# A change to a kernel

A Trainium2 kernel in raw Bass. Each change is traced through the code before it is run; then its result is given, and at the end why.

## The inputs

From the reference program:

~~~python
D_MODEL = 1024
BATCH = 1
SEQ = 512
DEPTH = 2
CTX_LEN = 256
GRID_W = 64
HEAD_DIM = 64
ROPE_BASE = 10000.0
EPS = 1e-6
NEG_INF = -1e30
GDN_HEADS = D_MODEL // 128
GDN_DIM = 64
GDN_CHUNK = 64
SHORT_CONV = 3
DIFF_HEADS = D_MODEL // 256
DIFF_DIM = 64
DIFF_VDIM = 2 * DIFF_DIM
Q_BLOCK = 128
SWA_HEADS = D_MODEL // 128
SWA_KV_HEADS = 2
SWA_GROUP = SWA_HEADS // SWA_KV_HEADS
SWA_WINDOW = 128
SWA_BLOCK = 128
HY_CH = D_MODEL // 2
HY_ORDER = 2
HY_BANDS = 16
HY_EMB = 1 + 2 * HY_BANDS
HY_HID = 64
HY_MIN_DECAY = math.log(1e-2) / 1.5
HY_MAX_DECAY = math.log(1e-2) / 0.3
D_FF = ((8 * D_MODEL // 3 + 127) // 128) * 128
FFN_CONV = 3
N_MOD = 6
AB_SPLITS = (3 * GDN_HEADS * GDN_DIM, GDN_HEADS * GDN_DIM, 2 * GDN_HEADS, 2 * GDN_HEADS,
             DIFF_HEADS * 2 * DIFF_DIM, DIFF_HEADS * 2 * DIFF_DIM, DIFF_HEADS * DIFF_VDIM)
AB_OUT = GDN_HEADS * GDN_DIM + DIFF_HEADS * DIFF_VDIM
CD_OUT = SWA_HEADS * HEAD_DIM + HY_CH
~~~

The reference program's inputs, by name, type and shape:

~~~text
x: float32 [1, 512, 1024]
c: float32 [1, 1024]
ctx: float32 [1, 256, 1024]
c_ctx: float32 [1024]
w_mod: float32 [2, 1024, 6144]
b_mod: float32 [2, 6144]
norm_g: float32 [2, 4, 1024]
ffn_w_up: float32 [2, 1024, 5632]
ffn_conv: float32 [2, 3, 5632]
ffn_w_down: float32 [2, 2816, 1024]
ab_w_in: float32 [1, 1024, 3616]
ab_w_out: float32 [1, 1024, 1024]
gdn_conv: float32 [1, 3, 1536]
gdn_a_log: float32 [1, 2, 8]
gdn_dt_bias: float32 [1, 2, 8]
gdn_norm_g: float32 [1, 64]
diff_lambda: float32 [1, 4, 64]
diff_norm_g: float32 [1, 128]
cd_w_in: float32 [1, 1024, 2304]
cd_w_out: float32 [1, 1024, 1024]
swa_sink: float32 [1, 8]
hy_conv: float32 [1, 3, 1536]
hy_w1: float32 [1, 33, 64]
hy_b1: float32 [1, 64]
hy_w2: float32 [1, 64, 64]
hy_b2: float32 [1, 64]
hy_w3: float32 [1, 64, 2048]
hy_freq: float32 [1, 2, 64]
hy_bias: float32 [1, 2, 512]
~~~

## The kernel

This version passes the check below. Parts that the changes do not touch are left out, as marked.

~~~python
import math
from contextlib import ExitStack
import numpy as np
import concourse.bass as bass
from concourse import mybir
F32 = mybir.dt.float32
ALU = mybir.AluOpType
ACT = mybir.ActivationFunctionType
AX = mybir.AxisListType
D = 1024
KT = D // 128
N_X, N_Z = 512, 256
N_ALL = N_X + N_Z
TX, TZ = N_X // 128, N_Z // 128
TT = TX + TZ
D_FF = 2816
FT = D_FF // 128
EPS = 1e-6
HEAD = 64
# ... lines 20 to 23 left out
CX, CZ = N_X // CHUNK, N_Z // CHUNK
# ... lines 25 to 64 left out
    both = lambda a: np.tile(a, (2, 1))
    two = lambda fwd, bwd: both(np.concatenate([fwd, bwd], axis=1))
# ... lines 67 to 102 left out
class Core:
    def __init__(self, nc, a, ctx):
        self.nc, self.a, self.ctx = nc, a, ctx
        self.at = 0
        self.mem = ctx.enter_context(nc.sbuf_tensor("mem", [128, 53200], F32))
        self.ps = ctx.enter_context(nc.psum_tensor("banks", [128, 8, 512], F32))
# ... lines 109 to 117 left out
        self.stat = self.room(256)
# ... lines 119 to 138 left out
    def issue(self, sp, stage, freed, ahead=RING, earlier=None):
        lo, hi = self.range_of[stage]
        for n in range(self.issued, min(hi + ahead, len(self.loads))):
            if n - RING >= lo:
                sp.wait_ge(*freed(n - RING - lo))
            elif earlier:
# ... lines 145 to 166 left out
    def link(ins):
        count[0] += 1
        ins.then_inc(sem, 1)
        eng.wait_ge(sem, count[0])
# ... lines 171 to 179 left out
    def sem(name):
        c.spent.append(c.nc.alloc_semaphore(f"{name}_{n}"))
        return c.spent[-1]
# ... lines 183 to 197 left out
class Modulation:
    LOADS = 6 * 4
    def __init__(self, c, l):
        self.c, self.l = c, l
        o = c.arena_size - 3072
        self.mod, self.bias = c.arena[:, o:o + 1536], c.arena[:, o + 1536:o + 3072]
        self.gain = c.small[:, 0:512]
        self.weights = c.arena[:, o - 2048:o].rearrange("p (k n) -> p k n", k=2)
    def load_biases(self, eng, came):
        a, l = self.c.a, self.l
        for g in range(4):
            for r in range(2):
                p = slice(32 * g + r, 32 * g + r + 1)
                eng.dma_start(self.bias[p, :].rearrange("p (i n) -> p i n", i=6),
                              a["b_mod"][l:l + 1, :].rearrange("a (i g n) -> a i g n", i=6, g=4)[:, :, g, :])\
                    .then_inc(came, 16)
    def load_gains(self, eng, came):
        a, l = self.c.a, self.l
        for g in range(4):
            for r in range(2):
                p = slice(32 * g + r, 32 * g + r + 1)
# ... lines 219 to 231 left out
    def drain(self, i, bank):
        c = self.c
        for g in range(4):
            p = slice(32 * g, 32 * g + 2)
            last = c.nc.vector.tensor_tensor(self.mod[p, 256 * i:256 * i + 256], c.ps[p, bank, 0:256],
                                             self.bias[p, 256 * i:256 * i + 256], ALU.add)
# ... lines 238 to 248 left out
        both = chunks(w)
# ... lines 250 to 267 left out
def project_features(c, name, n_tiles, dst, kind, z=N_Z, taps=None, cols=256, ahead=RING):
    nc = c.nc
    st, sem = stage(c)
    lo, _ = c.range_of[name]
    ht = ht_view(c)
    per = cols // 128
# ... lines 274 to 278 left out
    with st, nc.Block() as block:
        product, drained, done, last_out = sem("product"), sem("drained"), sem("done"), sem("last_out")
        rotated, dve_chain = sem("rotated"), sem("dve_chain")
# ... lines 282 to 312 left out
        def _(act):
# ... lines 314 to 316 left out
            for n in range(n_tiles):
                act.wait_ge(product, n + 1)
                px, pz = c.ps[:, 2 * (n % slots), :], c.ps[:, 2 * (n % slots) + 1, 0:z]
                if kind == "rope":
                    if n >= 2:
                        act.wait_ge(done, n - 1)
                    nc.scalar.activation(raw[:, n % 2, :], px, ACT.Copy).then_inc(drained, 1)
                elif conv:
                    nc.scalar.activation(dst[:, n, 0:N_X], px, ACT.Identity, scale=taps(1, n)).then_inc(drained, 1)
                else:
                    nc.scalar.activation(dst[:, n, 0:N_X], px, ACT.Silu if kind == "silu" else ACT.Copy)\
                        .then_inc(drained, 1)
                if z:
                    if conv:
                        nc.scalar.activation(dst[:, n, N_X:N_X + z], pz, ACT.Identity,
                                             scale=taps(1, n)).then_inc(drained, 1)
                    else:
                        nc.scalar.activation(dst[:, n, N_X:N_X + z], pz, ACT.Silu if kind == "silu" else ACT.Copy)\
# ... lines 335 to 340 left out
        def _(dve):
            link = chain(dve, dve_chain)
            for n in range(n_tiles):
# ... lines 344 to 346 left out
                    dve.wait_ge(rotated, n + 1)
                    link(nc.vector.tensor_tensor(turned_sin[:, n % 2, :], c.ps[:, 6 + n % 2, :], c.tab["sin"], ALU.mult))
                    nc.vector.tensor_tensor(dst[:, n, 0:N_X], turned_cos[:, n % 2, :], turned_sin[:, n % 2, :],
                                            ALU.add).then_inc(done, 1)
                elif conv:
                    dve.wait_ge(drained, per_tile * (n + 1))
                    convolve(c, link, dst[:, n, :], c.ps[:, 2 * (n % slots), :], c.ps[:, 2 * (n % slots) + 1, :], z,
                             lambda t: taps(t, n)).then_inc(done, 1)
def convolve(c, link, y, px, pz, z, tap):
    v = c.nc.vector
    parts = [(y[:, 0:N_X], px, N_X)] + ([(y[:, N_X:N_X + z], pz, z)] if z else [])
    for out, src, n in parts:
        step = v.scalar_tensor_tensor(out[:, 1:n], src[:, 0:n - 1], tap(0), out[:, 1:n], ALU.mult, ALU.add)
        if n == parts[-1][2]:
            link(step)
    for out, src, n in parts:
        step = v.scalar_tensor_tensor(out[:, 0:n - 1], src[:, 1:n], tap(2), out[:, 0:n - 1], ALU.mult, ALU.add)
    return step
def outc(c):
    return c.arena[:, 0:KT * N_ALL].rearrange("p (k t) -> p k t", k=KT)
def diff_buffers(c):
    o = KT * N_ALL
    qk = c.arena[:, o:o + 8 * N_ALL].rearrange("p (k t) -> p k t", k=8)
    v = c.arena[:, o + 8 * N_ALL:o + 8 * N_ALL + TT * 512].rearrange("p (t e) -> p t e", t=TT)
    return qk, v, o + 8 * N_ALL + TT * 512
def diff_attention(c):
    nc = c.nc
    st, sem = stage(c)
    qk, v, o = diff_buffers(c)
    out = outc(c)
    prob = c.arena[:, o:o + 6 * N_ALL].rearrange("p (b s m) -> p b s m", b=3, s=2)
    o += 6 * N_ALL
# ... lines 379 to 385 stand in the diff
    n_units = len(units)
# ... lines 387 to 439 stand in the diff
                    pe.wait_ge(written, h - 1)
                for t in range(TT):
                    last = nc.tensor.transpose(flat[:, (h % 2) * 1024 + t * 128:(h % 2) * 1024 + (t + 1) * 128],
                                               by_unit[:, h * TT + t, :], c.tab["ident"])
                last.then_inc(back, 1)
        @block.scalar
        def _(act):
# ... lines 447 to 480 stand in the diff
                                     scale=c.stat[:, 204:205]).then_inc(written, 1)
        @block.vector
        def _(dve):
# ... lines 484 to 513 stand in the diff
                                        .to_broadcast([128, TT, 128]), ALU.mult).then_inc(normed, 1)
def gdn_buffers(c):
    o = KT * N_ALL
    qkv = c.arena[:, o:o + 12 * N_ALL].rearrange("p (k t) -> p k t", k=12)
    gate = c.arena[:, o + 12 * N_ALL:o + 16 * N_ALL].rearrange("p (k t) -> p k t", k=4)
    return qkv, gate, o + 16 * N_ALL
SMALL = ("g", "beta", "gc", "exp_gc", "exp_tail", "exp_last", "beta_exp_gc", "work")
def small(c, name):
    i = SMALL.index(name)
    return c.small[:, 96 * i:96 * i + 96]
def chunk_of(step, direction):
    if step < CZ:
        return N_X + CHUNK * (step if direction == 0 else CZ - 1 - step)
    return CHUNK * (step - CZ if direction == 0 else CX - 1 - (step - CZ))
def head_norm(c, buf, tiles, n_sum, extra, finish, sq, root):
    nc = c.nc
    st, sem = stage(c)
    sq, root = (ap.rearrange("p (b t) -> p b t", t=N_ALL) for ap in (sq, root))
    flat = c.ps.rearrange("p b n -> p (b n)")
    with st, nc.Block() as block:
        squared, summed, logged, rooted, dve_chain = \
            (sem(n) for n in ("squared", "summed", "logged", "rooted", "dve_chain"))
        @block.tensor
        def _(pe):
            for n in range(len(tiles)):
                pe.wait_ge(squared, n + 1)
                if n >= 4:
                    pe.wait_ge(logged, n - 3)
                s = (n % 4) * 2
                nc.tensor.matmul(c.ps[:, s, :], c.tab["heads"], sq[:, n % 2, 0:N_X], start=True, stop=True)
                nc.tensor.matmul(c.ps[:, s + 1, 0:N_Z], c.tab["heads"], sq[:, n % 2, N_X:N_ALL],
                                 start=True, stop=True).then_inc(summed, 1)
        @block.scalar
        def _(act):
            def square(n):
                if n < len(tiles):
                    if n >= 2:
                        act.wait_ge(summed, n - 1)
                    nc.scalar.activation(sq[:, n % 2, :], buf[:, tiles[n], :], ACT.Square).then_inc(squared, 1)
            square(0)
            for n in range(len(tiles)):
                square(n + 1)
                act.wait_ge(summed, n + 1)
                nc.scalar.activation(root[:, n, :], flat[:, (n % 4) * 1024:(n % 4) * 1024 + N_ALL],
                                     ACT.Ln, bias=EPS, scale=1.0 / n_sum).then_inc(logged, 1)
            for n in range(len(tiles)):
                act.wait_ge(logged, n + 1)
                nc.scalar.activation(root[:, n, :], root[:, n, :], ACT.Exp, bias=extra(n),
                                     scale=-0.5).then_inc(rooted, 1)
        @block.vector
        def _(dve):
            link = chain(dve, dve_chain)
            for n in range(len(tiles)):
                dve.wait_ge(rooted, n + 1)
# ... lines 568 to 579 left out
def chunk_products(c):
    nc = c.nc
    st, sem = stage(c)
# ... lines 583 to 585 left out
    bank = lambda g, what: c.ps[:, 4 * (g % 2) + what, :]
    groups = N_ALL // 128
    q_and_k = qkv.rearrange("p (u k) t -> p k u t", u=3)[:, :, 0:2]
    def place(copy, g, what, cross):
        for chunk in range(2):
            hh = 1 - chunk if cross else chunk
            t = slice(128 * g + 64 * chunk, 128 * g + 64 * chunk + 64)
            src = bank(g, what)[64 * chunk:64 * chunk + 64, :].rearrange("p (v h e) -> p v h e", v=4, h=2)[:, :, hh]
            last = copy((k_rows, v)[what][64 * hh:64 * hh + 64, :, t], src)
        return last
    with st, nc.Block() as block:
        turned, multiplied, dve_drained, act_drained = (sem(n) for n in ("turned", "multiplied", "dve_drained", "act_drained"))
        @block.tensor
        def _(pe):
            for g in range(groups):
# ... lines 601 to 606 left out
                last.then_inc(turned, 1)
                for half in range(2):
                    t = slice(128 * g + 64 * half, 128 * g + 64 * half + 64)
                    for p in range(4):
                        for hh in range(2):
                            pa = slice(64 * hh, 64 * hh + 64)
# ... lines 613 to 617 left out
        def _(act):
            for g in range(groups):
                act.wait_ge(turned, g + 1)
                copy = lambda dst, src: nc.scalar.activation(dst, src, ACT.Copy)
                place(copy, g, 0, False)
                place(copy, g, 1, False).then_inc(act_drained, 1)
        @block.vector
        def _(dve):
            for g in range(groups):
                dve.wait_ge(act_drained, g + 1)
                place(nc.vector.tensor_copy, g, 0, True)
                place(nc.vector.tensor_copy, g, 1, True)
                dve.wait_ge(multiplied, g + 1)
                for half in range(2):
                    t = slice(128 * g + 64 * half, 128 * g + 64 * half + 64)
# ... lines 633 to 638 left out
class DeltaBuffers:
    def __init__(self, c):
        qkv, _, o = gdn_buffers(c)
        x, z = (ap.rearrange("p t d -> p (t d)") for ap in (c.x, c.z))
        cut = lambda ap, at: [ap[:, i:i + 512] for i in range(at, ap.shape[1] - 511, 512)]
        pool = cut(c.arena, o + 4 * N_ALL) + cut(c.ring, 4 * N_ALL) + [c.tab["cos"], c.tab["sin"]] + idle_tables(c)
        pool += cut(x, 0) + cut(z, 0)
        take = lambda n: [pool.pop() for _ in range(n)]
        self.q, self.k, self.v = (qkv[:, 4 * i:4 * i + 4, :] for i in range(3))
        self.kd, self.Y, self.S, self.T, self.X, self.D = (take(2) for _ in range(6))
        self.A, self.E, self.qd = (take(4) for _ in range(3))
        self.g_tri, self.kept, self.r, self.k_tail = take(4)
        self.v_new = self.r
def delta_rule(c):
    nc = c.nc
    st, sem = stage(c)
# ... lines 655 to 668 left out
    halves = (slice(0, 64), slice(64, 128))
    NL = len(LEVELS)
    PE_STEPS, DVE_STEPS = 2 + 2 * NL, 2 + 3 * NL
    first = lambda s: s < CZ // 2 or CZ <= s < CZ + CX // 2
    GR, LEVEL, REC, OUT = 0, (1, 2), (3, 4), 5
    blocks = [(p, pa, slice(64 * p, 64 * p + 64)) for p in range(4) for pa in halves]
    both = [(pa, slice(64 * n, 64 * n + 64)) for n in range(8) for pa in halves]
    pair = lambda b: (2 * b, 2 * b + 1) if 0 <= b < STEPS // 2 else None
    with st, nc.Block() as block:
# ... lines 678 to 681 left out
        qk_ready, inverse, out_ps, out_added = (sem(n) for n in ("qk_ready", "inverse", "out_ps", "out_added"))
        level_ps, level_sb, less_eye, of_four = ([sem(f"{n}{i}") for i in range(2)]
                                                 for n in ("level_ps", "level_sb", "less_eye", "of_four"))
        state, v_ready, kept = (sem(n) for n in ("state", "v_ready", "kept"))
# ... lines 686 to 688 left out
        def _(pe):
# ... lines 690 to 696 left out
            def products(i, lhs, rhs):
                for pa, fr in both:
                    last = mm(c.ps[pa, LEVEL[i], fr], lhs[pa, fr], rhs[pa, fr], start=True, stop=True)
                last.then_inc(level_ps[i], 1)
            def square(s):
                pe.wait_ge(level_sb[s % 2], DVE_STEPS * (s // 2) + 1)
                products(s % 2, m.X[s % 2], m.T[s % 2])
# ... lines 704 to 710 left out
            def correction(s, n):
                pe.wait_ge(level_sb[s % 2], DVE_STEPS * (s // 2) + 4 + 3 * n)
                products(s % 2, m.X[s % 2], m.T[s % 2])
# ... lines 714 to 721 left out
            def new_values(s):
                pe.wait_ge(inverse, s + 1)
# ... lines 724 to 801 left out
        def _(act):
            f = nc.scalar.activation
            def row_decay(s):
# ... lines 805 to 807 left out
                f(m.qd[s % 4], c.ps[:, GR, :], ACT.Exp).then_inc(decays_q, 1)
            def decay(s):
                f(m.E[s % 4], m.E[s % 4], ACT.Abs).then_inc(abs_done, 1)
                act.wait_ge(abs_done, s + 1)
                f(m.E[s % 4], m.E[s % 4], ACT.Exp, scale=-1.0).then_inc(decays, 1)
            def inverse_of_four(s):
                act.wait_ge(level_ps[s % 2], PE_STEPS * (s // 2) + 2)
                f(m.D[s % 2], c.ps[:, LEVEL[s % 2], :], ACT.Copy).then_inc(of_four[s % 2], 1)
            def values(s):
                for r in range(2):
                    act.wait_ge(v_ps[r], s + 1)
                f(m.v_new.rearrange("p (u n) -> p u n", u=2), c.ps[:, REC[0]:REC[1] + 1, 0:256], ACT.Copy).then_inc(v_ready, 1)
            def keep_output(s):
                if first(s):
                    act.wait_ge(out_ps, s + 1)
                    for r in range(2):
                        last = f(chunk(out, s, r), pairs(half(c.ps[:, OUT, :], r)), ACT.Copy)
                    last.then_inc(out_added, 1)
            for b in range(-2, STEPS // 2):
                now, ahead, later = pair(b), pair(b + 1), pair(b + 2)
                if now:
                    values(now[0])
# ... lines 830 to 837 left out
                if now:
                    values(now[1])
# ... lines 840 to 844 left out
        def _(pool):
# ... lines 846 to 856 left out
            def below_four(s):
# ... lines 858 to 860 left out
                tt(four(m.X[s % 2]), four(m.A[s % 4]), mask(0), ALU.mult).then_inc(n_ready, 1)
            def from_eye(s):
                pool.wait_ge(n_ready, s + 1)
                if s >= 2:
                    pool.wait_ge(inverse, s - 1)
                tt(eight(m.D[s % 2]), eye, eight(m.X[s % 2]), ALU.subtract).then_inc(less_eye[s % 2], 1)
# ... lines 867 to 883 left out
            def scale_inverse(s):
# ... lines 885 to 888 left out
                tt(eight(m.Y[s % 2]), eight(m.D[s % 2]), rows("beta", s), ALU.mult).then_inc(inverse, 1)
# ... lines 890 to 894 left out
            def keep_state(s):
                pool.wait_ge(state, s + 1)
                tt(eight(m.kept), eight(m.S[s % 2]), rows("exp_last", s), ALU.mult).then_inc(kept, 1)
# ... lines 898 to 930 left out
        def _(dve):
# ... lines 932 to 941 left out
            def turn_four(s):
                dve.wait_ge(n_ready, s + 1)
                v.transpose(m.T[s % 2], m.X[s % 2]).then_inc(level_sb[s % 2], 1)
# ... lines 945 to 947 left out
            def turn_inverse_of_four(s):
                dve.wait_ge(of_four[s % 2], s // 2 + 1)
                v.transpose(m.X[s % 2], m.D[s % 2]).then_inc(level_sb[s % 2], 1)
# ... lines 951 to 957 left out
            def turn(s, n):
                dve.wait_ge(level_sb[s % 2], DVE_STEPS * (s // 2) + 5 + 3 * n)
                v.transpose(m.X[s % 2], m.D[s % 2]).then_inc(level_sb[s % 2], 1)
# ... lines 961 to 965 left out
            def states(s):
                for r in range(2):
                    dve.wait_ge(state_ps[r], s + 1)
                dve.wait_ge(kept, s + 1)
# ... lines 970 to 972 left out
                v.tensor_tensor(by_bank(m.S[(s + 1) % 2]), by_bank(m.kept), c.ps[:, REC[0]:REC[1] + 1, 0:256],
# ... lines 974 to 1045 left out
    st, sem = stage(c)
# ... lines 1047 to 1068 left out
def mix_and_up(c, l, z, name, src):
    nc, a = c.nc, c.a
    st, sem = stage(c)
    tiles = list(range(TT if z else TX))
    last_pair = len(tiles) - 2
    units = [(j, t) for p in tiles[::2] for j in range(4) for t in (p, p + 1)]
# ... lines 1075 to 1083 left out
    junk, wide_junk = c.arena[:, o + 4 * D:o + 4 * D + 256], c.small[:, 0:D]
    rstd, norm_rstd = c.stat[:, 0:TT], c.stat[:, 16:16 + TT]
    squares = branch_squares(c, 4)
    early, late = ((0, N_X), (N_X, N_ALL)) if z else ((0, 256), (256, N_X))
    with st, nc.Block() as block:
        product, act_out, dve_out, squared = (sem(n) for n in ("product", "act_out", "dve_out", "squared"))
        summed, rooted, scaled_branch, added = (sem(n) for n in ("summed", "rooted", "scaled_branch", "added"))
        norm_rooted, scaled, turned, act_norm, dve_norm = (sem(n) for n in ("norm_rooted", "scaled", "turned",
                                                                          "act_norm", "dve_norm"))
        act_chain, up_product, drained, convolved, gated, done, dve_chain = \
            (sem(n) for n in ("act_chain", "up_product", "drained", "convolved", "gated", "done", "dve_chain"))
# ... lines 1095 to 1099 left out
        def _(pe):
# ... lines 1101 to 1110 left out
            def turn(i):
# ... lines 1112 to 1118 left out
                last.then_inc(turned, 1)
# ... lines 1120 to 1167 left out
        def _(act):
            f = nc.scalar.activation
            square_link, link = chain(act, squared), chain(act, act_chain)
            def keep(n):
                j, t = units[n]
                act.wait_ge(product, n + 1)
                if t >= 4:
                    act.wait_ge(turned, t - 3)
                f(y[:, t % 4, 256 * j:256 * j + 256], c.ps[:, unit_banks[n % 4], 0:256], ACT.Copy).then_inc(act_out, 1)
# ... lines 1177 to 1180 left out
            def branch_root(i):
                act.wait_ge(summed, i + 1)
                f(rstd[:, i:i + 1], rstd[:, i:i + 1], ACT.Sqrt, bias=EPS, scale=1.0 / D).then_inc(rooted, 1)
            def norm_root(i):
                act.wait_ge(added, i + 1)
                link(f(wide_junk, token_tile(c, i), ACT.Square, accum_out=norm_squares(c)[:, i:i + 1]))
                f(norm_rstd[:, i:i + 1], norm_squares(c)[:, i:i + 1], ACT.Sqrt, bias=EPS, scale=1.0 / D).then_inc(norm_rooted, 1)
            def modulate(i):
                act.wait_ge(turned, i + 1)
# ... lines 1190 to 1210 left out
            for n in range(FT):
                for half in range(2):
# ... lines 1213 to 1217 left out
                    f(dst[:, 0:N_X], c.ps[:, bank, :], ACT.Identity, scale=middle_tap(n, half)).then_inc(drained, 1)
                    if z:
                        f(dst[:, N_X:n_all], c.ps[:, bank + 1, 0:z], ACT.Identity,
                          scale=middle_tap(n, half)).then_inc(drained, 1)
# ... lines 1222 to 1225 left out
        def _(dve):
# ... lines 1227 to 1229 left out
            def keep(n):
                j, t = units[n]
                dve.wait_ge(product, n + 1)
                if t >= 4:
                    dve.wait_ge(turned, t - 3)
                v.tensor_copy(y[:, t % 4, 256 * j:256 * j + 256], c.ps[:, unit_banks[n % 4], 0:256]).then_inc(dve_out, 1)
            def sum_squares(i):
                dve.wait_ge(squared, per_pair * (i // 2) + 7 + i % 2)
                v.reduce_sum(rstd[:, i:i + 1], squares[:, i, :], AX.X).then_inc(summed, 1)
            def add(i):
                dve.wait_ge(rooted, i + 1)
# ... lines 1241 to 1245 left out
            def scale(i):
# ... lines 1247 to 1249 left out
            def modulate(i):
                dve.wait_ge(turned, i + 1)
# ... lines 1252 to 1288 left out
class Spread:
    def __init__(self, c, l, sem):
        self.c, self.l, self.m = c, l, Modulation(c, l)
        self.turned, self.columns, self.gate_rows, self.gate, self.gates_dve, self.gates_act = (
            sem(n) for n in ("columns_turned", "columns", "gate_rows", "gate", "gates_dve", "gates_act"))
    def turn_columns(self, half, banks):
# ... lines 1295 to 1302 left out
        last.then_inc(self.turned, 1)
    def keep_columns(self, dve, half, banks):
        c = self.c
        v = c.nc.vector
        dve.wait_ge(self.turned, half + 1)
# ... lines 1308 to 1348 left out
class RowChain:
    def __init__(self, c, sem, n_chunks, ht=None, y=None):
# ... lines 1351 to 1353 left out
        self.rstd, self.norm_rstd = c.stat[:, 0:TT], c.stat[:, 16:16 + TT]
        self.junk = c.small[:, 512:512 + 128]
        names = ("squared", "summed", "rooted", "inverted", "gated", "added", "norm_squared", "norm_rooted", "norm_inverted",
                 "scaled", "turned", "act_norm", "dve_norm")
        (self.squared, self.summed, self.rooted, self.inverted, self.gated, self.added, self.norm_squared, self.norm_rooted,
         self.norm_inverted, self.scaled, self.turned, self.act_norm, self.dve_norm) = (sem(n) for n in names)
    def sum_squares(self, dve, i, squared):
        dve.wait_ge(self.squared, squared)
        self.c.nc.vector.reduce_sum(self.rstd[:, i:i + 1], self.squares[:, i, :], AX.X).then_inc(self.summed, 1)
    def branch_root(self, act, i):
        act.wait_ge(self.summed, i + 1)
        self.c.nc.scalar.activation(self.rstd[:, i:i + 1], self.rstd[:, i:i + 1], ACT.Sqrt, bias=EPS,
                                    scale=1.0 / D).then_inc(self.rooted, 1)
    def add(self, dve, i):
        c, y = self.c, self.y
        v = c.nc.vector
        dve.wait_ge(self.rooted, i + 1)
        v.reciprocal(self.rstd[:, i:i + 1], self.rstd[:, i:i + 1]).then_inc(self.inverted, 1)
# ... lines 1372 to 1376 left out
    def norm_root(self, act, i, ready=None):
        c = self.c
        act.wait_ge(*(ready or (self.added, i + 1)))
        c.nc.scalar.activation(self.y[:, i, :], token_tile(c, i), ACT.Square,
                               accum_out=norm_squares(c)[:, i:i + 1]).then_inc(self.norm_squared, 1)
        act.wait_ge(self.norm_squared, i + 1)
        c.nc.scalar.activation(self.norm_rstd[:, i:i + 1], norm_squares(c)[:, i:i + 1], ACT.Sqrt, bias=EPS,
                               scale=1.0 / D).then_inc(self.norm_rooted, 1)
    def scale(self, dve, i):
        v = self.c.nc.vector
        dve.wait_ge(self.norm_rooted, i + 1)
        v.reciprocal(self.norm_rstd[:, i:i + 1], self.norm_rstd[:, i:i + 1]).then_inc(self.norm_inverted, 1)
# ... lines 1389 to 1391 left out
    def turn(self, pe, i, banks, depth=1):
# ... lines 1393 to 1400 left out
        last.then_inc(self.turned, 1)
    def modulate_act(self, act, i, banks):
        c = self.c
        act.wait_ge(self.turned, i + 1)
# ... lines 1405 to 1409 left out
    def modulate_dve(self, dve, i, banks):
        c = self.c
        dve.wait_ge(self.turned, i + 1)
# ... lines 1413 to 1418 left out
class Down:
    CHUNKS, BANKS = 8, 4
    def __init__(self, c, l, groups, sem, rows, side=None):
        self.c, self.rows, self.side = c, rows, side
        self.lo = c.range_of[f"down{l}"][0]
        self.units = [(u, j, t) for u, group in enumerate(groups) for j in range(self.CHUNKS) for t in group]
# ... lines 1425 to 1458 left out
    def keep_act(self, act, n):
        _, j, t = self.units[n]
        act.wait_ge(self.product, n + 1)
        self.c.nc.scalar.activation(self.rows.y[:, t, 128 * j:128 * j + 128], self.c.ps[:, n % self.n_banks, 0:128],
                                    ACT.Copy).then_inc(self.act_out, 1)
# ... lines 1464 to 1474 left out
    def square(self, act, n):
# ... lines 1476 to 1479 left out
        self.c.nc.scalar.activation(self.rows.junk, self.rows.y[:, t, 128 * j:128 * j + 128], ACT.Square,
                                    accum_out=self.rows.squares[:, t, j:j + 1]).then_inc(self.rows.squared, 1)
class Features:
    def __init__(self, c, name, n_tiles, dst, kind, sem, banks, z=0, taps=None, cols=256, work=None, turn_banks=(6, 7)):
        self.c, self.name, self.n_tiles, self.dst, self.kind, self.z, self.taps = c, name, n_tiles, dst, kind, z, taps
        self.turn_banks = turn_banks
        self.lo, self.per, self.banks, self.cols = c.range_of[name][0], cols // 128, banks, cols
        self.per_tile = 2 if z else 1
        names = ("product", "drained", "done", "rotated", "chain")
        self.product, self.drained, self.done, self.rotated, self.dve_chain = (sem(f"{name}_{n}") for n in names)
# ... lines 1490 to 1527 left out
    def scalar(self, act, between=None):
        c = self.c
        f = c.nc.scalar.activation
        for n in range(self.n_tiles):
            act.wait_ge(self.product, n + 1)
            px, pz = c.ps[:, self.bank(n)[0], :], c.ps[:, self.bank(n)[-1], 0:self.z]
            if self.kind == "rope":
                if n >= 2:
                    act.wait_ge(self.done, n - 1)
                f(self.raw[:, n % 2, :], px, ACT.Copy).then_inc(self.drained, 1)
                if self.z:
                    f(self.dst[:, n, N_X:N_X + self.z], pz, ACT.Copy).then_inc(self.drained, 1)
            else:
                f(self.dst[:, n, 0:N_X], px, ACT.Identity, scale=self.taps(1, n)).then_inc(self.drained, 1)
# ... lines 1542 to 1546 left out
        link = chain(dve, self.dve_chain)
# ... lines 1548 to 1560 left out
def down_and_project(c):
    nc, a = c.nc, c.a
    st, sem = stage(c)
# ... lines 1564 to 1575 left out
    with st, nc.Block() as block:
# ... lines 1577 to 1638 left out
        def _(act):
# ... lines 1640 to 1674 left out
            for t in range(0, TT, 2):
                act.wait_ge(v_product, t + 1)
                nc.scalar.activation(v_[:, t, :], c.ps[:, (0, 2, 4, 5)[t % 4], 0:128], ACT.Copy).then_inc(v_act, 1)
# ... lines 1678 to 1721 left out
def down_and_store(c):
    nc = c.nc
    st, sem = stage(c)
    rows = RowChain(c, sem, Down.CHUNKS)
    down = Down(c, 1, [(0, 1), (2, 3)], sem, rows)
    n_units, half = len(down.units), len(down.units) // 2
# ... lines 1728 to 1767 left out
class GdnGates:
# ... lines 1769 to 1775 left out
        self.came, self.product, self.sums, self.act_step, self.dve_step, self.rates_in = (sem(n) for n in names)
# ... lines 1777 to 1864 left out
    def exps(self, eng):
        c, f = self.c, self.c.nc.scalar.activation
        eng.wait_ge(self.dve_step, 14)
        self.act(eng, f(small(c, "exp_gc"), small(c, "gc"), ACT.Exp))
        self.act(eng, f(small(c, "exp_last"), small(c, "exp_last"), ACT.Exp))
        self.act(eng, f(small(c, "exp_tail"), small(c, "exp_tail"), ACT.Exp))
# ... lines 1871 to 1874 left out
class Lambda:
    def __init__(self, c, sem):
# ... lines 1877 to 1880 left out
        self.came, self.step, self.exped = sem("lambda_in"), sem("lambda_step"), sem("lambda_exped")
    def load(self, eng):
        c = self.c
        eng.dma_start(self.rows, c.a["diff_lambda"][0].partition_broadcast(128)).then_inc(self.came, 16)
        eng.dma_start(c.stat[:, 204:205], c.a["diff_norm_g"][0].unsqueeze(1)).then_inc(self.came, 16)
    def dot(self, eng):
# ... lines 1887 to 1890 left out
        v.tensor_reduce(self.dots, self.prod, AX.X, ALU.add).then_inc(self.step, 1)
    def exp(self, eng):
        eng.wait_ge(self.step, 2)
        self.c.nc.scalar.activation(self.dots, self.dots, ACT.Exp).then_inc(self.exped, 1)
    def join(self, eng):
        c, v = self.c, self.c.nc.vector
        eng.wait_ge(self.exped, 1)
        v.tensor_tensor(c.stat[:, 203:204], self.dots[:, 1:2], self.dots[:, 0:1], ALU.subtract).then_inc(self.step, 1)
# ... lines 1899 to 1901 left out
def first_block(c):
    nc, a = c.nc, c.a
    st, sem = stage(c)
    ht = ht_view(c)
    out = outc(c).rearrange("p k t -> p (k t)")
    qk, v_, _ = diff_buffers(c)
# ... lines 1908 to 1924 left out
    lam = Lambda(c, sem)
# ... lines 1926 to 1928 left out
    with st, nc.Block() as block:
        ident_in, table_in, rows_in, cond = sem("ident_in"), sem("table_in"), sem("rows_in"), sem("cond")
        x_in = [sem(f"x_in_{t}") for t in range(TT)]
        rows_turned, columns = sem("rows_turned"), sem("row_columns")
# ... lines 1933 to 1940 left out
        diff_qk = Features(c, "diff_qk", 8, qk, "rope", sem, [(0, 1), (2, 3)], z=N_Z, work=out[:, 0:3072], turn_banks=(6, 6))
# ... lines 1942 to 2025 left out
        def _(act):
# ... lines 2027 to 2045 left out
            for n, (j, t) in enumerate(v_units):
                if n % 2 == 0:
                    act.wait_ge(v_product, n + 1)
                    nc.scalar.activation(v_[:, t, 256 * j:256 * j + 256], c.ps[:, n % 4, 0:256], ACT.Copy).then_inc(v_act, 1)
# ... lines 2050 to 2113 left out
def cd_buffers(c):
    at = [KT * N_ALL]
# ... lines 2116 to 2125 left out
    prob = take(3 * 640).rearrange("p (b m) -> p b m", b=3)
    turned = take(4 * 640).rearrange("p (b m) -> p b m", b=4)
    return out, q, k, k2, v, prob, turned, u, work
def window_attention(c):
    nc, a = c.nc, c.a
    st, sem = stage(c)
    out, q_, k_, k2, v_, prob, turned, _, _ = cd_buffers(c)
    top, neg, total, sink_exp = (c.stat[:, 2 * i:2 * i + 2] for i in range(4))
    sink, neg_sink = c.stat[:, 16:24], c.stat[:, 24:32]
    units = [(q, h) for q in range(TX) for h in range(8)]
    n_units = len(units)
    scale = HEAD ** -0.5
    flat = c.ps.rearrange("p b n -> p (b n)")
    score = lambda u: flat[:, (u % 2) * 1024:(u % 2) * 1024 + 640]
    turn = flat[:, 2048:2048 + 640]
    window = lambda q: range(max(0, q - 1), min(TX, q + 2))
    tiles = lambda q: [TX, TX + 1] + list(window(q))
    with st, nc.Block() as block:
        names = ("sink_in", "ready", "scored", "maxed", "exped", "sink_exped", "weighed", "turned_ps", "turned_sb",
                 "valued", "written", "dve_chain")
        sink_in, ready, scored, maxed, exped, sink_exped, weighed, turned_ps, turned_sb, valued, written, dve_chain = \
# ... lines 2147 to 2151 left out
        def _(pe):
            pe.wait_ge(ready, 1)
            for i in range(n_units + 4):
                if i < n_units:
                    q, h = units[i]
                    if i >= 2:
                        pe.wait_ge(exped, i - 1)
                    pa = slice(64 * (h % 2), 64 * (h % 2) + 64)
                    lhs, keys, s = q_[pa, h // 2, q * 128:(q + 1) * 128], k2[pa, h // 4, :], score(i)
                    w = window(q)
                    first = w[0] * 128
# ... lines 2163 to 2167 left out
                    last.then_inc(scored, 1)
                if 0 <= i - 2 < n_units:
                    u = i - 2
                    q, h = units[u]
                    pe.wait_ge(weighed, u + 1)
                    if u:
                        pe.wait_ge(turned_sb, u)
# ... lines 2175 to 2177 left out
                    last.then_inc(turned_ps, 1)
                if i % 2 == 0 and 0 <= i - 4 < n_units:
                    u = i - 4
                    q, h = units[u]
                    pe.wait_ge(turned_sb, u + 2)
# ... lines 2183 to 2191 left out
                    last.then_inc(valued, 1)
        @block.scalar
        def _(act):
            for i in range(n_units + 2):
                if 0 <= i - 2 < n_units:
                    u = i - 2
                    n = len(tiles(units[u][0])) * 128
                    act.wait_ge(turned_ps, u + 1)
                    if u >= 4:
                        act.wait_ge(valued, u // 2 - 1)
                    nc.scalar.activation(turned[:, u % 4, 0:n], turn[:, 0:n], ACT.Copy).then_inc(turned_sb, 1)
                if i < n_units:
                    q, h = units[i]
                    n = len(tiles(q)) * 128
                    act.wait_ge(maxed, i + 1)
                    if i >= 3:
                        act.wait_ge(turned_ps, i - 2)
                    nc.scalar.activation(prob[:, i % 3, 0:n], score(i)[:, 0:n], ACT.Exp, bias=neg[:, i % 2:i % 2 + 1],
                                         scale=scale, accum_out=total[:, i % 2:i % 2 + 1]).then_inc(exped, 1)
                    nc.scalar.activation(sink_exp[:, i % 2:i % 2 + 1], sink[:, h:h + 1], ACT.Exp,
                                         bias=neg[:, i % 2:i % 2 + 1]).then_inc(sink_exped, 1)
        @block.vector
        def _(dve):
# ... lines 2215 to 2222 left out
            for i in range(n_units + 5):
                if i < n_units:
# ... lines 2225 to 2228 left out
                    dve.wait_ge(scored, i + 1)
# ... lines 2230 to 2236 left out
                    v.tensor_scalar(neg[:, b], top[:, b], -scale, neg_sink[:, h:h + 1], ALU.mult, ALU.min)\
                        .then_inc(maxed, 1)
                if 0 <= i - 1 < n_units:
# ... lines 2240 to 2245 left out
                    v.tensor_scalar(prob[:, u % 3, 0:n], prob[:, u % 3, 0:n], total[:, b], None, ALU.mult)\
                        .then_inc(weighed, 1)
                if i % 2 and 0 <= i - 5 < n_units:
                    u = i - 5
                    q, h = units[u]
                    dve.wait_ge(valued, u // 2 + 1)
# ... lines 2252 to 2254 left out
        at = [KT * N_X]
# ... lines 2256 to 2273 left out
def turn_tiles(c, jobs, copies=()):
    nc = c.nc
    st, sem = stage(c)
    with st, nc.Block() as block:
        turned, act_out, dve_out, copied = sem("turned"), sem("act_out"), sem("dve_out"), sem("copied")
        @block.tensor
        def _(pe):
            for n, (_, blocks) in enumerate(jobs):
# ... lines 2282 to 2285 left out
                last.then_inc(turned, 1)
# ... lines 2287 to 2304 left out
    st, sem = stage(c)
# ... lines 2306 to 2349 left out
def filter_lags(c, hy, order):
    nc = c.nc
    st, sem = stage(c)
    sq = hy.tmp
    with st, nc.Block() as block:
        product, decayed, squared, used, summed, act_chain, combined = \
# ... lines 2356 to 2405 left out
def transform(c, src, hy, values, finish, finish_pool=None, join=None):
    nc = c.nc
    st, sem = stage(c)
    with st, nc.Block() as block:
# ... lines 2410 to 2422 left out
        def _(dve):
            link = chain(dve, chained)
            for f in range(2):
                for s in range(2):
                    dve.wait_ge(product, 2 * f + s + 1)
                    dve.wait_ge(even_out, 2 * f + s + 1)
                    total, mirrored, odd = values(s, 0, f), values(s, 1, f), c.ps[:, 4 * f + 2 * s + 1, :]
# ... lines 2430 to 2454 left out
def inverse(c, hy, by_token, finish):
    nc = c.nc
    st, sem = stage(c)
    with st, nc.Block() as block:
        product, chained = sem("product"), sem("chained")
        @block.tensor
        def _(pe):
            for i in range(4):
                cut = slice(i * 128, (i + 1) * 128)
# ... lines 2464 to 2480 left out
def hyena(c):
# ... lines 2482 to 2486 left out
    def tokens_of(k, t):
        first = 256 * (t % 2) + t // 2
# ... lines 2489 to 2502 left out
        one, part, other = (hy.tmp[:, i, :] for i in (4, 5, 6))
        for mirror, total in enumerate((one, other)):
# ... lines 2505 to 2568 left out
~~~

## The check

Each version is built for the chip and then run in the instruction-level simulator with its race detector on. The run must end, and the outputs must be finite and agree with the reference within bounds. A version can fail by a data race, a semaphore race, a deadlock, NaN or inf, wrong values, a read of memory that it has not written, or a refusal by the build. The simulator fills memory that was never written with NaN and refuses most reads of bytes that still belong to an earlier tile.

## Change 1, to the kernel above

~~~diff
--- before.py
+++ after.py
@@ -379,7 +379,10 @@
     turned = c.arena[:, o:o + 2 * N_ALL].rearrange("p (b m) -> p b m", b=2)
     raw = out[:, 0:4, :]
     by_unit = raw.rearrange("p k t -> p (k t)").rearrange("p (n e) -> p n e", e=128)
-    top, neg, total, lam = (c.stat[:, i * 4:i * 4 + 4].rearrange("p (b s) -> p b s", b=2) for i in range(4))
+    top, neg = (c.stat[:, i * 4:i * 4 + 4].rearrange("p (b s) -> p b s", b=2) for i in range(2))
+    total = c.stat[:, 64:72].rearrange("p (b s) -> p b s", s=2)
+    inverse = c.stat[:, 72:80].rearrange("p (b s) -> p b s", s=2)
+    ratio = c.stat[:, 80:84]
     rstd = c.stat[:, 16:16 + 4 * TT]
     junk = c.small[:, 768:896]
     units = [(q, h, 0) for h in range(4) for q in range(TX)] + [(q, h, N_X) for h in range(4) for q in (TX, TX + 1)]
@@ -387,53 +390,60 @@
     place = lambda u: units[u][1] * TT + units[u][0]
     scale = HEAD ** -0.5
     flat = c.ps.rearrange("p b n -> p (b n)")
-    score = lambda s: flat[:, s * 1024:s * 1024 + N_ALL]
-    turn = flat[:, 2048:2048 + N_ALL]
+    def score(u, s):
+        o = 1536 * (u % 2) + N_ALL * s
+        return flat[:, o:o + N_ALL]
+    turn = flat[:, 3072:3072 + N_ALL]
+    valued_at = flat[:, 3840:3968]
     with st, nc.Block() as block:
-        scored, maxed, exped, weighed = sem("scored"), sem("maxed"), sem("exped"), sem("weighed")
+        scored, maxed, exped, weighed = [sem("scored_0"), sem("scored_1")], sem("maxed"), sem("exped"), sem("weighed")
         turned_ps, turned_sb, valued, kept = sem("turned_ps"), sem("turned_sb"), sem("valued"), sem("kept")
         rooted, normed, back, written = sem("rooted"), sem("normed"), sem("back"), sem("written")
-        dve_chain, act_chain = sem("dve_chain"), sem("act_chain")
+        dve_chain, act_chain, bank_shared = sem("dve_chain"), sem("act_chain"), sem("bank_shared")
         def keys(u):
             return range(units[u][2] // 128, TT)
         @block.tensor
         def _(pe):
-            def scores(u, s):
+            def scores(u):
                 q, h, first = units[u]
-                if u:
-                    pe.wait_ge(exped, 2 * (u - 1) + s + 1)
-                r = slice(64 * s, 64 * s + 64)
-                lhs = qk[r, h, q * 128:(q + 1) * 128]
-                if not first:
-                    nc.tensor.matmul(score(s)[:, 0:N_X], lhs, qk[r, 4 + h, 0:N_X], start=True, stop=True)
-                nc.tensor.matmul(score(s)[:, N_X:N_ALL], lhs, qk[r, 4 + h, N_X:N_ALL],
-                                 start=True, stop=True).then_inc(scored, 1)
+                if u >= 2:
+                    pe.wait_ge(exped, 2 * (u - 2) + 2)
+                cut = 1024 - N_ALL
+                parts = [(1, N_X, N_ALL), (0, N_X, N_ALL)] if first else \
+                    [(0, 0, N_X), (1, 0, cut), (1, cut, N_ALL), (0, N_X, N_ALL)]
+                for s, a, b in parts:
+                    r = slice(64 * s, 64 * s + 64)
+                    if (s, a, first) == (0, N_X, 0):
+                        pe.wait_ge(bank_shared, u + 1)
+                    last = nc.tensor.matmul(score(u, s)[:, a:b], qk[r, h, q * 128:(q + 1) * 128], qk[r, 4 + h, a:b],
+                                            start=True, stop=True)
+                    if b == N_ALL:
+                        last.then_inc(scored[s], 1)
+                    elif s:
+                        last.then_inc(bank_shared, 1)
             def turn_unit(u):
                 pe.wait_ge(weighed, u + 1)
                 if u:
-                    pe.wait_ge(turned_sb, u)
+                    pe.wait_ge(kept, u)
                 for m in keys(u):
                     last = nc.tensor.transpose(turn[:, m * 128:(m + 1) * 128],
                                                prob[:, u % 3, 0, m * 128:(m + 1) * 128], c.tab["ident"])
                 last.then_inc(turned_ps, 1)
             def values(u):
                 pe.wait_ge(turned_sb, u + 1)
-                if u >= 2:
-                    pe.wait_ge(kept, u - 1)
                 h = units[u][1]
                 for m in keys(u):
-                    last = nc.tensor.matmul(c.ps[:, 6 + u % 2, 0:128], turned[:, u % 2, m * 128:(m + 1) * 128],
+                    last = nc.tensor.matmul(valued_at, turned[:, u % 2, m * 128:(m + 1) * 128],
                                             v[:, m, h * 128:(h + 1) * 128], start=m == keys(u)[0], stop=m == TT - 1)
                 last.then_inc(valued, 1)
-            for i in range(n_units + 3):
-                if i < n_units:
-                    scores(i, 0)
-                if 0 <= i - 2 < n_units:
-                    turn_unit(i - 2)
-                if i < n_units:
-                    scores(i, 1)
-                if 0 <= i - 3 < n_units:
-                    values(i - 3)
+            scores(0)
+            for i in range(n_units + 2):
+                if i + 1 < n_units:
+                    scores(i + 1)
+                if 0 <= i - 2:
+                    values(i - 2)
+                if 0 <= i - 1 < n_units:
+                    turn_unit(i - 1)
             for h in range(4):
                 pe.wait_ge(normed, h + 1)
                 if h >= 2:
@@ -447,34 +457,33 @@
             link = chain(act, act_chain)
             def exps(u, s):
                 first = units[u][2]
-                act.wait_ge(maxed, 2 * u + s + 1)
+                act.wait_ge(maxed, 2 * u + 2)
                 if u >= 3:
                     act.wait_ge(turned_ps, u - 2)
-                nc.scalar.activation(prob[:, u % 3, s, first:N_ALL], score(s)[:, first:N_ALL], ACT.Exp,
+                nc.scalar.activation(prob[:, u % 3, s, first:N_ALL], score(u, s)[:, first:N_ALL], ACT.Exp,
                                      bias=neg[:, u % 2, s:s + 1], scale=scale,
-                                     accum_out=total[:, u % 2, s:s + 1]).then_inc(exped, 1)
-            for i in range(n_units + 4):
+                                     accum_out=total[:, u % 4, s:s + 1]).then_inc(exped, 1)
+            def turned_copy(u):
+                first = units[u][2]
+                act.wait_ge(turned_ps, u + 1)
+                nc.scalar.activation(turned[:, u % 2, first:N_ALL], turn[:, first:N_ALL], ACT.Copy).then_inc(turned_sb, 1)
+            def keep(u):
+                act.wait_ge(valued, u + 1)
+                nc.scalar.activation(by_unit[:, place(u), :], valued_at, ACT.Copy,
+                                     scale=inverse[:, u % 4, 0:1]).then_inc(kept, 1)
+                act.wait_ge(kept, u + 1)
+                link(nc.scalar.activation(junk, by_unit[:, place(u), :], ACT.Square,
+                                          accum_out=rstd[:, place(u):place(u) + 1]))
+            for i in range(n_units + 2):
+                if i >= 2:
+                    turned_copy(i - 2)
                 if i < n_units:
                     exps(i, 0)
-                if 0 <= i - 2 < n_units:
-                    u = i - 2
-                    act.wait_ge(turned_ps, u + 1)
-                    if u >= 2:
-                        act.wait_ge(valued, u - 1)
-                    first = units[u][2]
-                    nc.scalar.activation(turned[:, u % 2, first:N_ALL], turn[:, first:N_ALL],
-                                         ACT.Copy).then_inc(turned_sb, 1)
+                if i >= 2:
+                    keep(i - 2)
                 if i < n_units:
                     exps(i, 1)
-                if 0 <= i - 4 < n_units:
-                    u = i - 4
-                    act.wait_ge(valued, u + 1)
-                    nc.scalar.activation(by_unit[:, place(u), :], c.ps[:, 6 + u % 2, 0:128], ACT.Copy).then_inc(kept, 1)
-                    act.wait_ge(kept, u + 1)
-                    link(nc.scalar.activation(junk, by_unit[:, place(u), :], ACT.Square,
-                                              accum_out=rstd[:, place(u):place(u) + 1]))
-            link(nc.scalar.activation(rstd, rstd, ACT.Ln, bias=EPS, scale=1.0 / 128))
-            nc.scalar.activation(rstd, rstd, ACT.Exp, scale=-0.5).then_inc(rooted, 1)
+            nc.scalar.activation(rstd, rstd, ACT.Sqrt, bias=EPS, scale=1.0 / 128).then_inc(rooted, 1)
             for h in range(4):
                 act.wait_ge(back, h + 1)
                 nc.scalar.activation(out[:, 4 + h, :], flat[:, (h % 2) * 1024:(h % 2) * 1024 + N_ALL], ACT.Copy,
@@ -484,30 +493,32 @@
             link = chain(dve, dve_chain)
             def maxima(u, s):
                 first = units[u][2]
-                dve.wait_ge(scored, 2 * u + s + 1)
-                link(nc.vector.reduce_max(top[:, u % 2, s:s + 1], score(s)[:, first:N_ALL], AX.X))
+                dve.wait_ge(scored[s], u + 1)
+                link(nc.vector.reduce_max(top[:, u % 2, s:s + 1], score(u, s)[:, first:N_ALL], AX.X))
                 if u >= 2:
                     dve.wait_ge(exped, 2 * u - 2)
                 nc.vector.tensor_scalar(neg[:, u % 2, s:s + 1], top[:, u % 2, s:s + 1], -scale, None,
                                         ALU.mult).then_inc(maxed, 1)
-            for i in range(n_units + 1):
-                if i < n_units:
-                    maxima(i, 0)
-                if i:
-                    u = i - 1
-                    first = units[u][2]
-                    b = u % 2
-                    dve.wait_ge(exped, 2 * u + 2)
-                    link(nc.vector.reciprocal(total[:, b, :], total[:, b, :]))
-                    link(nc.vector.tensor_tensor(lam[:, b, 1:2], total[:, b, 1:2], c.stat[:, 203:204], ALU.mult))
-                    link(nc.vector.tensor_scalar(prob[:, u % 3, 1, first:N_ALL], prob[:, u % 3, 1, first:N_ALL],
-                                                 lam[:, b, 1:2], None, ALU.mult))
-                    nc.vector.scalar_tensor_tensor(prob[:, u % 3, 0, first:N_ALL], prob[:, u % 3, 0, first:N_ALL],
-                                                   total[:, b, 0:1], prob[:, u % 3, 1, first:N_ALL],
-                                                   ALU.mult, ALU.add).then_inc(weighed, 1)
-                if i < n_units:
-                    maxima(i, 1)
+            def weigh(u):
+                first = units[u][2]
+                b = u % 4
+                dve.wait_ge(exped, 2 * u + 2)
+                if u >= 4:
+                    dve.wait_ge(kept, u - 3)
+                link(nc.vector.reciprocal(inverse[:, b, :], total[:, b, :]))
+                link(nc.vector.scalar_tensor_tensor(ratio[:, b:b + 1], inverse[:, b, 1:2], c.stat[:, 203:204],
+                                                    total[:, b, 0:1], ALU.mult, ALU.mult))
+                nc.vector.scalar_tensor_tensor(prob[:, u % 3, 0, first:N_ALL], prob[:, u % 3, 1, first:N_ALL],
+                                               ratio[:, b:b + 1], prob[:, u % 3, 0, first:N_ALL],
+                                               ALU.mult, ALU.add).then_inc(weighed, 1)
+            for i in range(-1, n_units + 1):
+                if 0 <= i - 1:
+                    weigh(i - 1)
+                if i + 1 < n_units:
+                    for s in range(2):
+                        maxima(i + 1, s)
             dve.wait_ge(rooted, 1)
+            link(nc.vector.reciprocal(rstd, rstd))
             for h in range(4):
                 units_of = by_unit[:, h * TT:(h + 1) * TT, :]
                 nc.vector.tensor_tensor(units_of, units_of, rstd[:, h * TT:(h + 1) * TT].unsqueeze(2)
~~~

### Trace

1. The hunks, in order.
   - Stat views: `top`, `neg` stay at stat 0:8. `lam` goes. `total` becomes 64:72 (four slots), `inverse` is 72:80, `ratio` is 80:84.
   - PSUM map: `score(u, s)` starts at `1536 * (u % 2) + 768 * s`. `turn` is 3072:3840 and `valued_at` is 3840:3968.
   - Semaphores: `scored` becomes two, and `bank_shared` is new.
   - PE: `scores(u)` issues both halves in parts. `turn_unit` waits on `kept`, and `values` loses its `kept` wait. The loop is rescheduled.
   - ACT: `exps` waits for both maxima. `turned_copy` and `keep` are new, and `keep` scales by `inverse`. The root becomes Sqrt.
   - DVE: `weigh` uses `ratio`; `maxima` runs one unit ahead; a reciprocal of `rstd` is added.

2. Bank map.
   - Even u, s=0: columns 0:768, which is bank 0 and bank 1 columns 0:256. Even u, s=1: 768:1536, which is bank 1 columns 256:512 and all of bank 2.
   - Odd u takes banks 3, 4, 5 in the same way.
   - `turn` takes bank 6 and bank 7 columns 0:256; `valued_at` takes bank 7 columns 256:384.
   - With `cut = 256`, the parts for u=0 are (0,0,512) in bank 0, (1,0,256) at 768:1024 in bank 1, (1,256,768) at 1024:1536 in bank 2, and (0,512,768) at 512:768 in bank 1. No matmul crosses a bank or exceeds 512 columns.
   - Transposes m=0..3 land in bank 6, m=4,5 in bank 7.

3. Can two row tiles meet in bank 1? s=0 uses partitions 0:64 and s=1 uses 64:128, so these are different row tiles. The Trainium skill's page on PSUM says different row tiles may not write one bank together. The s=1 part in bank 1 increments `bank_shared`, since `b == 256` and `s` is 1. The later s=0 part waits `bank_shared >= u + 1`. Units 0..15 have `first == 0` and each increments once, so the count is 1 at u=0, 8 at u=7, 16 at u=15. Units 16..23 issue only (1,512,768) in bank 2 or 5 and (0,512,768) in bank 1 or 4, so no wait is needed. Closed by the `pe.wait_ge(bank_shared, u + 1)` line.

4. Does `scored` cover every part? For u<16, `scored[1]` rides on (1,256,768), issued after (1,0,256). `scored[0]` rides on the last part, after (0,0,512). The TensorE page states that matmuls complete in program order. DVE takes s=0 first, reading banks 0 and 1. Bank 1's s=1 write finished before the final part, and bank 2 is not read. `maxima(u, 1)` comes after `scored[0]`, so no PE write remains in bank 1. Each semaphore counts exactly once per unit.

5. ACT against DVE in bank 1: `exps(u, 0)` waits `maxed >= 2 * u + 2`, so both reduce_max reads of that unit are over. DVE may then read unit u+1 in the other three banks. PE overwrites unit u-2's banks after `exped >= 2 * (u - 2) + 2`: 2 for u=2, 44 for u=23. ACT issues exps in unit order, so this covers both halves.

6. Bank 7 is shared by `turn` and `valued_at`. `turn_unit(u)` waits `kept >= u`, hence `keep(u-1)` has read `valued_at`. `values(u)` waits `turned_sb >= u + 1`, hence the ACT copy has left bank 7. Can a transpose clear an accumulation in progress? The group in `values(i - 2)` is issued wholly before `turn_unit(i - 1)`, whose `kept` wait also requires its completion. Closed.

7. The removed `valued` wait before the `turned` copy: `turned_copy(u)` rewrites slot u%2, read by `values(u-2)`. ACT ran `keep(u-2)` in iteration u, waiting `valued >= u - 1`, before `turned_copy(u)` in iteration u+2. Closed by `act.wait_ge(valued, u + 1)` in `keep`.

8. First trips, for deadlock.
   - PE issues scores(0), scores(1). DVE runs maxima 0 and 1, bringing `maxed` to 4. ACT does exps 0 and 1, bringing `exped` to 4.
   - DVE i=1: weigh(0) needs exped 2; maxima(2) needs scored 3. PE i=1: scores(2) needs exped 2, and turn_unit(0) needs weighed 1.
   - ACT i=2: turned_copy(0) needs turned_ps 1; exps(2,0) needs maxed 6; keep(0) needs valued 1. PE i=2: scores(3) needs exped 4, already there, then values(0). Then exps(2,1) brings exped to 6.
   - turn_unit(1) needs weighed 2 and kept 1, both supplied.
   - ACT i=3: exps(3,0) needs maxed 8, from maxima(3), which needs scored 4 and exped 4. keep(1) needs values(1), placed after scores(4), which needs exped 6. That came from iteration 2.

9. Middle and last trips. At ACT i=10, keep(8) depends on PE i=10, where scores(11) needs exped 20; exps(9,1) supplies it. At the end, PE i=24 does values(22), turn_unit(23); i=25 does values(23). ACT i=25 does turned_copy(23), keep(23). DVE i=24 does weigh(23). No count is left short.

10. Slot reuse.
    - `prob[u % 3]` is rewritten after `turned_ps >= u - 2`, so turn_unit(u-3) is done, and through `weighed` so is weigh(u-3).
    - `total[u % 4]` is last read by weigh(u-4), covered by the same wait.
    - `inverse` slot b is read by keep(u-4), and `kept >= u - 3` precedes the rewrite; for u=4 that is kept 1.
    - `ratio` is DVE only; its old reader incremented `weighed`, which led to `kept`.
    - `neg` still has `exped >= 2 * u - 2`. `top` for u-2 was read before `maxed`, which led to `exped` and to scores(u), so `scored` orders its rewrite.

11. Same-engine reads after writes in `weigh`: the reciprocal is linked before `ratio` reads `inverse`, and `ratio` is linked before the prob instruction. ACT reads `inverse[:, u % 4, 0:1]` after `turned_ps`, which descends from `weighed`. The square in `keep` follows its own `kept >= u + 1`.

12. Arithmetic. Before: p0/T0 + p1*L/T1, with L at stat 203. Now prob0 is p0 + p1*(L*T0/T1), and `keep` multiplies by 1/T0. These are equal. The operand order of scalar_tensor_tensor, (in0 op0 scalar) op1 in1, gives exactly this. Exponentials are at most 1 after the maximum is removed, and each total is at least about 1 and at most 768, so nothing overflows. `Copy` with a per-partition scale is the form of the retained final output copy at stat 204.

13. Root. `rstd` 16:40 holds 24 columns, and `place(u)` = 6h + q fills each once. The last square is linked before Sqrt with bias EPS, then comes `rooted`. The DVE reciprocal is linked before the multiplications. Sqrt followed by reciprocal equals the old exp(-0.5 ln). `normed` descends from `rooted`, so the final transposes into banks 0..3 follow every score read.

14. New stat columns 64:84. They lie inside the 256 reserved and clear of 0:8, 16:40, 203 and 204. Whether another stage keeps live values there is in omitted lines; no printed line does. In this stage every column is written before it is read: `total` by accum_out, `inverse` by reciprocal, `ratio` by its own instruction. The local name `inverse` hides the module function only inside this function, which does not call it.

15. No fault emerged. The riskiest new access is the s=0 write into the bank shared with s=1, closed by `pe.wait_ge(bank_shared, u + 1)`; next is the shared bank 7, closed by `pe.wait_ge(kept, u)`. The remaining doubt is stat 64:84 in omitted stages. The forecast is that the version passes.

Verdict before the run: it passes the check (chance of passing: 87 in 100).

### Result

The version passed the check.

## Why change 1 passed

A near version failed with a data race:

~~~text
PsumBankConflict: PSUM bank conflict (core 0): PE WRITE(banks) and the earlier PE WRITE(banks) both use PSUM bank 1, partitions 0-31, and nothing orders them: the earlier instruction is PE instruction #577 and engine PE is only synchronized with PE instructions through #575. PSUM collision: two Tensor Engine matmuls from different row tiles (stationary operands at SBUF partitions 64 and 0, tiling mode 64x128) write the same PSUM bank quadrant (partitions 0-127 and 0-127) without ordering. The PE array runs different row tiles of one tiling mode concurrently; on trn2 this is NRT error 1004 (PSUM_COLLISION) at 4 or more fp32 columns per matmul and silently wrong sums at 1-2 columns.
[cut]
~~~

From that version to this one (the hunks that bear on the fault; 4 others are left out):

~~~diff
--- before.py
+++ after.py
@@ -395,10 +395,10 @@
         return flat[:, o:o + N_ALL]
     turn = flat[:, 3072:3072 + N_ALL]
-    valued_at = lambda u: flat[:, 3840 + 128 * (u % 2):3968 + 128 * (u % 2)]
+    valued_at = flat[:, 3840:3968]
     with st, nc.Block() as block:
         scored, maxed, exped, weighed = [sem("scored_0"), sem("scored_1")], sem("maxed"), sem("exped"), sem("weighed")
         turned_ps, turned_sb, valued, kept = sem("turned_ps"), sem("turned_sb"), sem("valued"), sem("kept")
         rooted, normed, back, written = sem("rooted"), sem("normed"), sem("back"), sem("written")
-        dve_chain, act_chain = sem("dve_chain"), sem("act_chain")
+        dve_chain, act_chain, bank_shared = sem("dve_chain"), sem("act_chain"), sem("bank_shared")
         def keys(u):
             return range(units[u][2] // 128, TT)
@@ -414,12 +414,16 @@
                 for s, a, b in parts:
                     r = slice(64 * s, 64 * s + 64)
+                    if (s, a, first) == (0, N_X, 0):
+                        pe.wait_ge(bank_shared, u + 1)
                     last = nc.tensor.matmul(score(u, s)[:, a:b], qk[r, h, q * 128:(q + 1) * 128], qk[r, 4 + h, a:b],
                                             start=True, stop=True)
                     if b == N_ALL:
                         last.then_inc(scored[s], 1)
+                    elif s:
+                        last.then_inc(bank_shared, 1)
             def turn_unit(u):
                 pe.wait_ge(weighed, u + 1)
                 if u:
-                    pe.wait_ge(turned_sb, u)
+                    pe.wait_ge(kept, u)
                 for m in keys(u):
                     last = nc.tensor.transpose(turn[:, m * 128:(m + 1) * 128],
~~~

The easiest place to break is the PSUM bank that the two score halves share. With `o = 1536 * (u % 2) + N_ALL * s`, even units put s=0 columns 512:768 in bank 1 columns 0:256, and s=1 columns 0:256 in bank 1 columns 256:512. Odd units share bank 4 in the same way. The operands start at partition 0 for s=0 and 64 for s=1, so these are two row tiles.

The rule is in the message and on the skill's PSUM page: different row tiles may not write one bank at once, and software must order them. In-order completion of matmuls is not that ordering.

The near version issued the same parts without a wait. Its message names bank 1 and stationary operands at partitions 64 and 0, likely part `(1, 0, cut)` followed by `(0, N_X, N_ALL)`; it does not print the later instruction's id. Here `last.then_inc(bank_shared, 1)` rides on the first, and `pe.wait_ge(bank_shared, u + 1)` stands before the second. Units 16 to 23 issue only one part per half, in different banks.

Bank 7 is the other shared bank. `pe.wait_ge(kept, u)` keeps the transposes off it until ACT has read `valued_at`, and `pe.wait_ge(turned_sb, u + 1)` keeps the value matmuls off it until `turn` is copied. The near version's `turn_unit` waited for `turned_sb` and not for `kept`, with two `valued_at` slots in bank 7; the printed message shows no fault from that.

On a chip. No chip run of this version is shown, and a pass in the simulator leaves that open.

The trace in hindsight. The forecast was right. Step 3 decided it: it found the two row tiles in bank 1 and closed them with the `bank_shared` wait, counting 16 increments for units 0 to 15; the near version's message confirms the hazard. Step 6 closed bank 7 by the right waits. The counts in steps 5, 8 and 9 (`exped` 44 in step 5, `maxed` 8 in step 8, `exped` 20 in step 9) hold on recount. Step 14 left open whether an omitted stage keeps live values in stat 64:84; the pass shows no harm in the simulated run.

To carry over. When score regions are packed so that matmuls of one tiling mode with stationary operands at partitions 0 and 64 write the same PSUM bank quadrant, check for a wait or an explicit drain between the two writes, on the PE itself; disjoint columns and in-order completion do not replace it.
